# A change to a kernel

A Trainium2 kernel in raw Bass. Each change is traced through the code before it is run; then its result is given, and at the end why.

## The inputs

From the reference program:

~~~python
D_MODEL = 2048
BATCH = 1
SEQ = 256
DEPTH = 1
D_CONV = D_MODEL // 2
CONV_GROUPS = 16
CONV_WIDTH = 3
D_ATTN = D_MODEL - D_CONV
N_HEADS = 8
HEAD_DIM = D_ATTN // N_HEADS
D_MIX = D_CONV + D_ATTN
D_IN = 4 * D_CONV + 4 * D_ATTN
MOBA_BLOCK = 256
MOBA_TOPK = 3
Q_CHUNK = 64
EPS = 1e-6
CTX_LEN = 256
GRID_W = 64
HEAD_DIM_2 = 64
N_Q_HEADS = D_MODEL // (2 * HEAD_DIM_2)
N_KV_HEADS = N_Q_HEADS // 4
ATTN_WIDTH = N_Q_HEADS * HEAD_DIM_2
KV_WIDTH = N_KV_HEADS * HEAD_DIM_2
POOL_WINDOWS = (2, 4, 8, 16)
POOL_GROUPS = len(POOL_WINDOWS)
POOL_WIDTH = D_MODEL - ATTN_WIDTH
POOL_GROUP_DIM = POOL_WIDTH // POOL_GROUPS
MIX_WIDTH = ATTN_WIDTH + POOL_WIDTH
IN_WIDTH = ATTN_WIDTH + 2 * KV_WIDTH + POOL_WIDTH
D_FF = 4 * D_MODEL
WINDOW = 128
BLOCK = 128
ROPE_BASE = 10000.0
N_MOD = 6
NEG_INF = -1e30
_drawn_inputs = setup_inputs
def setup_inputs(seed=0):
    out = dict(first_inputs(seed))
    for name, value in second_inputs(seed + 1).items():
        if name != "x":
            out[name + "_2"] = value
    return out
def setup_inputs(seed=0):
    import zlib
    import numpy as np
    out = dict(_drawn_inputs(seed))
    spreads = {}
    factors = {'ctx_2': 4.045,
     'norm_attn_w_2': 8.0,
     'norm_mlp_w_2': 7.36,
     'attn_sink_2': 8.0,
     'pool_scale_2': 3.065,
     'final_norm_w_2': 2.915}
    for name, (base, spread) in spreads.items():
        noise = np.random.default_rng([zlib.crc32(name.encode()), seed]).standard_normal(out[name].shape)
        drawn = base * np.exp(spread * noise) if base else spread * noise
        out[name] = __import__('jax').numpy.asarray(drawn.astype(out[name].dtype))
    for name, factor in factors.items():
        out[name] = (out[name] * factor).astype(out[name].dtype)
    return out
~~~

## The kernel

This version passes the check below. Parts that the changes do not touch are left out, as marked.

~~~python
from contextlib import ExitStack, contextmanager
import numpy as np
import concourse.bass as bass
from concourse import mybir
ALU = mybir.AluOpType
ACT = mybir.ActivationFunctionType
AX = mybir.AxisListType
F32 = mybir.dt.float32
F32R = mybir.dt.float32r
BF16 = mybir.dt.bfloat16
P = 128
T = 256
D = 2048
KT = D // P
# ... lines 15 to 18 left out
HEADS = 8
CONV_TILES = 8
UNITS_IN, UNITS_OUT = 64, 16
UNITS_KV, UNITS_Q, UNITS_U = 8, 8, 8
MLP_GROUPS = 4
U_OUT1 = UNITS_IN
U_KV = U_OUT1 + UNITS_OUT
U_Q = U_KV + UNITS_KV
U_POOL = U_Q + UNITS_Q
U_OUT2 = U_POOL + UNITS_U
U_MLP = U_OUT2 + UNITS_OUT
UNITS = U_MLP + MLP_GROUPS * 2 * KT
RING = 4
WINDOWS = (2, 4, 8, 16)
PAD = 8
WIDE = 2 * T + 2
VEC = {}
_at = 0
for _name, _n in (("gain1", 16), ("conv_w", 24), ("conv_gain", 8), ("attn_gain", 8), ("q_gain", 1), ("k_gain", 1),
                  ("norm_attn", 16), ("norm_mlp", 16), ("b_ada", 96), ("pool_scale", 8), ("final", 16),
                  ("c", 16), ("c_ctx", 16)):
    VEC[_name] = _at
    _at += _n
NVEC = _at
ADA_TILES = 96
SH_A, SC_A, G_A, SH_M, SC_M, G_M = range(0, ADA_TILES, KT)
# ... lines 45 to 62 stand in the diff
        self.base, self.i, self.per, self.local = {}, None, {}, {}
    def value(self, name, back=0):
        v = self.base.get(name, 0) + self.local.get(name, 0) - back
        if self.i is None or not self.per.get(name, 0):
            return v
        return self.i * self.per[name] + v
    def next(self, name, back=0):
        self.local[name] = self.local.get(name, 0) + 1
        return self.value(name, back)
# ... lines 72 to 76 left out
    def lap(self, eng, n, name):
        self._close()
        per = LAPS.get(name, {})
        with eng.Fori(0, n) as i:
            self.i, self.per = i, per
            yield i
        assert self.local == per, (name, self.local)
        for name, count in per.items():
            self.base[name] = self.base.get(name, 0) + n * count
        self.i, self.per, self.local = None, {}, {}
def program(nc, t_in, out):
    with ExitStack() as ctx:
        def sb(name, shape, dt=F32):
            return ctx.enter_context(nc.sbuf_tensor(name, shape, dt))
        def sem(name):
            return ctx.enter_context(nc.semaphore(name))
        resid = sb("resid", [P, KT, T])
        actA_all = sb("actA", [P, KT * WIDE], F32R)
        actA = actA_all[:, 0:KT * 2 * T].rearrange("p (k n) -> p k n", k=KT)
        actU = actA_all[:].rearrange("p (k n) -> p k n", k=KT)
        actB = sb("actB", [P, KT, 2 * T], F32R)
# ... lines 98 to 101 left out
        vec = sb("vec", [P, NVEC])
        adav = sb("adav", [P, 2, ADA_TILES])
        scale_a = sb("scale_a", [P, 2, KT])
        scale_m = sb("scale_m", [P, KT])
        ident = sb("ident", [P, P])
        ones = sb("ones", [P, P])
# ... lines 108 to 116 left out
        t4 = sb("t4", [P, 4, T])
        sq = sb("sq", [P, 2, T])
        sm = sb("sm", [P, 48])
        W = sb("W", [P, 4096])
# ... lines 121 to 124 left out
        ctx_raw = W[:, 0:1024].rearrange("p (s t) -> p s t", s=4)
# ... lines 126 to 139 left out
        with nc.sbuf_tensor("x_tok", [P, 2, D], F32) as x_tok, nc.sbuf_tensor("ctx_tok", [P, 2, D], F32) as ctx_tok:
            xg = x_tok[:].rearrange("p a (k t) -> p (a k) t", t=T)
        xsq = W[:].rearrange("p (k t) -> p k t", t=T)
        with nc.sbuf_tensor("mix1", [P, 4, 8, T], F32) as mix1:
            pass
        y_attn, z_attn, y_conv, z_conv = (mix1[:, i] for i in range(4))
        with nc.sbuf_tensor("actC", [P, KT, 2 * T], F32R) as actC:
            pass
        with nc.sbuf_tensor("blk2", [P, 8192], F32) as blk2:
# ... lines 149 to 159 left out
        acc = sb("acc", [P, 8192])[:, 0:4096].rearrange("p (k t) -> p k t", k=KT)
        pool_w = ada_raw[:, 0].rearrange("p k n -> p (k n)").rearrange("p (g k n) -> p g k n", g=4, k=2)
        G = [ctx.enter_context(nc.psum_tensor(f"G{i}", [P, 512], F32)) for i in range(2)]
        ADA = ctx.enter_context(nc.psum_tensor("ADA", [P, 512], F32))
        M = ctx.enter_context(nc.psum_tensor("M", [P, 512], F32))
        S = [ctx.enter_context(nc.psum_tensor(f"S{i}", [P, 512], F32)) for i in range(4)]
        BC = M[:, 0:T]
        SUMS = S[1][:, 3 * P:3 * P + 4]
        ROT = M[:, T:2 * T]
        PART = S[0][:, 3 * P:3 * P + 4]
        CTX_BC = S[3][:, T:2 * T]
# ... lines 171 to 179 left out
        hi_done = sem("hi_done")
        lo_done = sem("lo_done")
        w_used = sem("w_used")
        evac_done = sem("evac_done")
# ... lines 184 to 188 left out
        sq_ready = sem("sq_ready")
        sum_ready = sem("sum_ready")
        sum_taken = sem("sum_taken")
        sq_added = sem("sq_added")
# ... lines 193 to 198 left out
        nt_ready = sem("nt_ready")
        nt_hi = sem("nt_hi")
        inA, inB, inC = sem("inA"), sem("inB"), sem("inC")
# ... lines 202 to 206 left out
            "v_turned", "v_copied", "p_turned", "p_copied", "p_copied2"))
        head_ready, head_copied = sem("head_ready"), sem("head_copied")
        qk_ready, z_exp, z_used = sem("qk_ready"), sem("z_exp"), sem("z_used")
        qr_ready = sem("qr_ready")
        rot_ready, rope_done = sem("rot_ready"), sem("rope_done")
# ... lines 212 to 218 stand in the diff
        dve_seq, act_seq = sem("dve_seq"), sem("act_seq")
        block = ctx.enter_context(nc.Block())
        @block.sync
        def _(sp):
            stream, ada_w = t_in["stream"], t_in["w_ada"]
            def place(n):
                unit, half = n // 2, n % 2
                if U_Q <= unit < U_OUT2:
                    s = (unit - U_Q) // 2
                    unit = U_Q + s if (unit - U_Q) % 2 == 0 else U_POOL + 2 * (3 - s // 2) + s % 2
                return 2 * unit + half
            def weight(slot, n, first=False):
                row = place(n) if isinstance(n, int) else sp.snap(n)
                if not first:
                    free = n - 3 if isinstance(n, int) else sp.snap(n - 3)
                    sp.wait_ge(lo_done, free)
                src = stream[row] if isinstance(row, int) else stream[bass.ds(row, 1)].rearrange("a p n -> (a p) n")
                sp.dma_start(raw[:, slot, :], src).then_inc(raw_full[slot], 16)
            sp.dma_start(vec[:], t_in["vec"]).then_inc(vec_in, 16)
            for b in range(4):
                sp.dma_start(resid[:, 4 * b:4 * b + 4, :], t_in["xT"][:, 4 * b:4 * b + 4, :]).then_inc(x_in[b], 16)
# ... lines 240 to 270 left out
            def weights(first, last):
                with sp.Fori(0, 2 * (last - first) // RING) as i:
                    for j in range(RING):
                        weight(j, i * RING + 2 * first + 8 + j)
            def gate_load(k):
                m, g = divmod(k, 4)
                src = ada_w[5 * KT:6 * KT].rearrange("(n m) p (g c) -> m g p n c", m=4, g=4)[m, g]
# ... lines 278 to 299 stand in the diff
            return slice(i + add, i + add + 1) if isinstance(i, int) else bass.ds(i + add if add else i, 1)
        class At:
            def __init__(self, base, per=0, i=0):
                self.base, self.per, self.i = base, per, i
            def unit(self, j, add=0, times=1):
                v = (self.base + j) * times + add
                return v if isinstance(self.i, int) and not self.i else self.i * (self.per * times) + v
            def loads(self, j, half):
                v = self.base // 2 + 2 + (2 * j + half) // 4
                return v if isinstance(self.i, int) and not self.i else self.i * (self.per // 2) + v
        @block.gpsimd
        def _(pool):
# ... lines 312 to 314 left out
            for t in range(2):
                pool.memset(sqsum[:, t * P:(t + 1) * P], 0.0).then_inc(sq_added, 1)
            pool.wait_ge(sq_added, 2)
# ... lines 318 to 348 left out
        def _(pe):
            turn = Turns()
            def half_unit(at, j, half, x, ready=None, ready_base=0, extra=0):
                slot = (2 * j + half) % RING
# ... lines 353 to 355 left out
                bank, wide = G[j % 2][:, 0:T], G[j % 2][:, 0:T + extra]
                for n in range(KT // 2):
# ... lines 358 to 360 left out
                    cols = slice(n * P, (n + 1) * P)
                    pe.matmul(wide, hi[:, slot, cols], x[:, k, 0:T + extra], start=(k == 0), stop=False, skip_group_check=True)
                    pe.matmul(wide, lo[:, slot, cols], x[:, k, 0:T + extra], start=False, stop=False, skip_group_check=True)
                    m = pe.matmul(bank, hi[:, slot, cols], x[:, k, T + extra:2 * T + extra], start=False, stop=(k == KT - 1),
                                  skip_group_check=True)
                m.then_inc(w_used, 1)
            def unit(at, j, x, ready=None, ready_base=0, ada=None):
                half_unit(at, j, 0, x, ready, ready_base)
                if ada is not None:
                    if ada % KT == 0 and ada > 0:
                        ada_turn()
                    else:
                        ada_rows(ada)
                half_unit(at, j, 1, x, ready, ready_base)
                if ada is not None and ada % KT == 0 and ada > 0:
                    ada_rows(ada)
            def pair_unit(at, j, x, ready=None, ready_base=0):
                pe.wait_ge(lo_done, at.unit(j, 2, 2))
                pe.wait_ge(evac_done, at.unit(j, -1))
                bank = G[j % 2]
                for k in range(KT):
                    slot, n = (2 * j + k // 8) % RING, k % 8
# ... lines 383 to 544 left out
            def total_sums(n):
                pe.wait_ge(sq_added, 2 + 16 * n)
                turn.base["sq"] = turn.value("sq") + 16
                token_sums(ssum, wait_sq=False)
# ... lines 549 to 584 left out
            def tile_scores(s):
                pe.wait_ge(qr_ready, turn.next("tile"))
                for t in range(2):
                    for h in range(2):
                        rows = slice(64 * h, 64 * h + 64)
                        bank = S[2 * h + t]
# ... lines 591 to 593 left out
                for t in range(2):
                    for h in range(2):
                        cols = slice(P, T) if t == 0 else slice(0, P)
                        pe.matmul(S[2 * h + t][:, cols], maskb[:, 0], maskb[:, 2 + t], start=False, stop=True,
                                  skip_group_check=True).then_inc(scores_ready, 1)
            def tile_turn():
                for c in ORDER:
                    pe.wait_ge(probs_scaled, turn.next("scaled"))
# ... lines 602 to 604 left out
            def tile_values(s):
                n = turn.next("values")
                pe.wait_ge(p_copied, n * 2 + HEADS)
                pe.wait_ge(p_copied2, n * 2)
                pe.wait_ge(inB, n + (KT - 1))
                pe.wait_ge(rope_done, turn.value("rot"))
                for k in range(4):
                    v = V2 if k < 2 else Vc
                    for h in range(2):
                        g = 128 * s + 64 * h
                        m = pe.matmul(M[64 * h:64 * h + 64, 0:T], v[:, k % 2, g:g + 64], turned[:, h, k, :],
                                      start=(k == 0), stop=(k == 3), tile_position=(0, 64 * h), skip_group_check=True)
                m.then_inc(head_ready, 1)
            def mix(i):
                pe.wait_ge(pooled_ready, i + 1)
                if i == 0:
# ... lines 621 to 639 stand in the diff
                                  skip_group_check=True)
                return m
            turn.base["scaled"] = HEADS
            at = At(U_Q)
            for s in range(8):
                unit(at, 2 * s, actA)
# ... lines 646 to 651 left out
                if s:
                    tile_turn()
                    pe.wait_ge(inB, turn.value("values") + KT)
# ... lines 655 to 660 left out
                if s:
                    tile_values((s - 1) % 2)
                else:
                    pe.wait_ge(v_copied, 12)
                tile_scores(s % 2)
                half_unit(at, 2 * s + 1, 1, actA)
# ... lines 667 to 683 stand in the diff
            def up_unit(at, j):
                half_unit(at, j, 0, actU, extra=2)
                half_unit(at, j, 1, actU, extra=2)
            def up_units(laps, base):
                with turn.lap(pe, laps, "pe mlp") as i:
# ... lines 689 to 694 left out
            def gate_sums():
                pe.wait_ge(gate_taken, KT)
                for m in range(KT):
                    x = pe.matmul(S[0][:, m:m + 1], gate_part[:, m * P:(m + 1) * P], ones[:, 0:1], start=(m == 0), stop=(m == KT - 1),
                                  skip_group_check=True)
                x.then_inc(gate_summed, 1)
            for g in range(MLP_GROUPS):
                base = U_MLP + 2 * KT * g
                if g == MLP_GROUPS - 1:
                    gate_sums()
                if g == 0:
# ... lines 706 to 709 left out
                    half_unit(at, 0, 1, actU, inA, 2 * KT, extra=2)
                    broadcast()
                    up_unit(at, 1)
                    up_units(7, base + 2)
                else:
                    up_units(8, base)
# ... lines 716 to 722 stand in the diff
            turn = Turns()
            def own(event):
                act.wait_ge(event, turn.next(event.name))
            def copy(dst, src):
                return act.activation(dst, src, ACT.Copy)
            def split(at, j, half=1):
                slot = (2 * j + half) % RING
                act.wait_ge(raw_full[slot], at.loads(j, half) * 16)
                act.wait_ge(w_used, at.unit(j, 1 + half, 2))
                copy(hi[:, slot], raw[:, slot]).then_inc(hi_done, 1)
                own(hi_done)
            def evacuated(at, j):
                act.wait_ge(evac_done, at.unit(j, 1))
            def evacuate(at, j, dst, func=ACT.Copy):
                act.wait_ge(w_used, at.unit(j, 2, 2))
                if not (isinstance(at.i, int) and at.base + j < 1):
                    act.wait_ge(evac_done, at.unit(j))
                act.activation(dst, G[j % 2][:, 0:T], func).then_inc(evac_done, 1)
                evacuated(at, j)
            def ada_copy(block):
                act.wait_ge(ada_used, (block + 1) * KT)
                copy(adas, ADA[:]).then_inc(ada_copied, 1)
                own(ada_copied)
# ... lines 746 to 751 stand in the diff
                src = t_in["w_ada"][row] if isinstance(row, int) else t_in["w_ada"][bass.ds(row, 1)].rearrange("a p n -> (a p) n")
                act.dma_start(ada_raw[:, 1].rearrange("p k n -> p (k n)"), src).then_inc(ada_full[1], 16)
            def head_probs():
                act.wait_ge(negmax_ready, turn.next("head"))
                act.activation(P1[:, 0:P], S[0][:, 0:P], ACT.Exp, bias=sm[:, 2:3], scale=sm[:, 4:5], accum_out=sm[:, 6:7])
                act.activation(P1[:, P:3 * P], S[0][:, P:3 * P], ACT.Exp, bias=sm[:, 3:4], scale=sm[:, 5:6],
                               accum_out=sm[:, 7:8]).then_inc(probs_ready, 1)
                own(probs_ready)
            def head_copies():
                act.wait_ge(v_turned, turn.value("head"))
                copy(Vt1, S[2][:, 0:T]).then_inc(v_copied, 1)
                own(v_copied)
                act.wait_ge(p_turned, turn.value("head"))
                copy(PT1, S[1][:, 0:3 * P]).then_inc(p_copied, 1)
                own(p_copied)
            def sums_used():
                n = turn.value("sum")
                if not (isinstance(n, int) and n == 0):
                    act.wait_ge(sum_ready, n)
# ... lines 771 to 812 left out
            def conv_body(n, tail, i, block=None):
# ... lines 814 to 844 left out
                last = i == CONV_TILES - 1
# ... lines 846 to 876 left out
            for t in range(2):
                act.activation(W[:, 0:D], ctx_tok[:, t], ACT.Square, accum_out=ss[:, 2 + t:3 + t]).then_inc(act_seq, 1)
                act.wait_ge(act_seq, turn.next("seq"))
# ... lines 880 to 886 left out
            def square(at, j, src):
                n = turn.next("sqs")
                evacuated(at, j)
                act.wait_ge(sq_added, n)
                act.activation(src[0], src[1], ACT.Square).then_inc(sq_ready, 1)
                own(sq_ready)
            def out_body(at, i, ctx_too):
                for j in range(4):
                    u = slice(i * 4 + j, i * 4 + j + 1) if isinstance(i, int) else bass.ds(i * 4 + j, 1)
# ... lines 896 to 909 stand in the diff
                own(v_copied)
            at = At(U_KV)
            for n in range(UNITS_KV):
                split(at, n, 0)
                if 4 <= n < 6:
                    act.wait_ge(v_turned, 5 + n)
                if n >= 6:
                    act.wait_ge(rope_done, n - 5)
                evacuate(at, n, kcT[:, n] if n < 2 else y2[:, n % 2])
# ... lines 919 to 925 stand in the diff
                    value_copy(Vc[:, :, P:T], 10)
                if n == 7:
                    value_copy(V2[:, :, 0:P], 11)
            def turned_copy(back):
                act.wait_ge(p_turned, turn.next("p_turned", 1) * 2 + HEADS + 1)
                c = back
                copy(turned[:, 0, :, c * P:(c + 1) * P],
                     S[c][:].rearrange("p (k t) -> p k t", k=4)).then_inc(p_copied, 1)
# ... lines 934 to 940 stand in the diff
                own(nt_hi)
            turn.base["values"] = HEADS
            turn.base["tile"] = HEADS
            at = At(U_Q)
            inner = slice(PAD, PAD + T)
            for s in range(8):
# ... lines 947 to 959 left out
                act.wait_ge(negmax_ready, turn.next("tile"))
# ... lines 961 to 986 left out
            for g in range(MLP_GROUPS):
                base = U_MLP + 2 * KT * g
# ... lines 989 to 999 left out
                last = g == MLP_GROUPS - 1
# ... lines 1001 to 1010 left out
        def _(dve):
            turn = Turns()
            turn.base[sq_added.name] = 2
            def own(event):
                dve.wait_ge(event, turn.next(event.name))
            BC3 = BC.rearrange("p (a t) -> p a t", a=1)
            CTX_BC3 = CTX_BC.rearrange("p (a t) -> p a t", a=1)
            def seq(ins):
                ins.then_inc(dve_seq, 1)
                dve.wait_ge(dve_seq, turn.next("seq"))
            def tt(dst, a, b, op):
                return dve.tensor_tensor(dst, a, b, op)
            def split(at, j, half=1):
                slot = (2 * j + half) % RING
                dve.wait_ge(hi_done, at.unit(j, 5 + half, 2))
                tt(lo[:, slot], raw[:, slot], hi[:, slot], ALU.subtract).then_inc(lo_done, 1)
                own(lo_done)
            def summed(at, j):
                dve.wait_ge(w_used, at.unit(j, 2, 2))
                dve.wait_ge(evac_done, at.unit(j))
                return G[j % 2][:, 0:T].rearrange("p (a t) -> p a t", a=1)
            def evacuated(at, j):
                dve.wait_ge(evac_done, at.unit(j, 1))
            def low(dst_hi, dst_lo, src, done, tiles=1):
                dve.wait_ge(nt_hi, turn.next("nt"))
                tt(dst_lo, src, dst_hi, ALU.subtract).then_inc(done, tiles)
# ... lines 1037 to 1042 stand in the diff
                    ins = dve.tensor_scalar(diag[:, t * P:(t + 1) * P], ident[:], rr[:, cols + t:cols + t + 1], None, ALU.mult)
                ins.then_inc(diag_ready, 1)
                own(diag_ready)
            def mean_square(src, n, width=2):
                dve.tensor_scalar(ms[:, 0:width], src, 1.0 / n, EPS, ALU.mult, ALU.add).then_inc(ms_ready, 1)
                own(ms_ready)
            def take_sums(dst, src, add=True):
                dve.wait_ge(sum_ready, turn.next("sum"))
                if add:
                    tt(dst, dst, src, ALU.add).then_inc(sum_taken, 1)
                    own(sum_taken)
                else:
                    dve.tensor_copy(dst, src).then_inc(sum_taken, 1)
                    own(sum_taken)
# ... lines 1057 to 1071 stand in the diff
            def silu(dst):
                dve.wait_ge(z_exp, turn.next("z"))
                seq(dve.tensor_scalar(ze, ze, 1.0, None, ALU.add))
                seq(dve.reciprocal(ze, ze))
                tt(dst, yz.rearrange("p (a t) -> p a t", a=1), ze.rearrange("p (a t) -> p a t", a=1),
                   ALU.mult).then_inc(z_used, 1)
            def ada_add(n, block):
                dve.wait_ge(ada_summed, n + 1)
                both = ADA[:, 0:32].rearrange("p (g m r) -> p r m g", m=4, r=2)
                tiles = slice(block * KT, (block + 1) * KT)
                for r in range(2):
                    ins = tt(adav[:, r, tiles].rearrange("p (m g) -> p m g", m=4), both[:, r],
                             col("b_ada", block * KT, KT).rearrange("p (m g) -> p m g", m=4), ALU.add)
                ins.then_inc(ada_added, 1)
# ... lines 1086 to 1117 left out
            def attended(i):
                seq(dve.scalar_tensor_tensor(z_attn[:, i], y_attn[:, i], col("attn_gain", i), z_attn[:, i], ALU.mult, ALU.mult))
# ... lines 1120 to 1155 left out
            def conv_body(j):
                at, tail, last = At(4 * HEADS + 4 * j), j == 0, j == CONV_TILES - 1
# ... lines 1158 to 1209 left out
            def lo_first(n):
                dve.wait_ge(hi_done, n + 1)
                tt(lo[:, n], raw[:, n], hi[:, n], ALU.subtract).then_inc(lo_done, 1)
                own(lo_done)
            def x_normed(b):
                tiles = slice(4 * b, 4 * b + 4)
                tt(xg[:, tiles], xg[:, tiles], BC3.to_broadcast([P, 4, T]), ALU.mult).then_inc(nt_ready, 1)
                own(nt_ready)
            def x_low(b):
                tiles = slice(4 * b, 4 * b + 4)
# ... lines 1220 to 1224 left out
            for r in range(2):
                tt(cpad[:, :, 6 + r], col("c", KT * r, KT), sm[:, KT * r:KT * (r + 1)], ALU.mult).then_inc(c_ready, 1)
                own(c_ready)
            for b in range(4):
                dve.wait_ge(x_in[b], 16)
# ... lines 1230 to 1241 stand in the diff
            x_low(0)
            x_low(1)
            x_normed(2)
            x_normed(3)
# ... lines 1246 to 1260 left out
            dve.wait_ge(sum_taken, turn.value("sum"))
# ... lines 1262 to 1272 left out
            tt(t4[:, 3:4], t4[:, 2:3], t4[:, 1:2], ALU.mult).then_inc(nt_ready, 1)
            own(nt_ready)
            def add_squares(s):
                dve.wait_ge(sq_ready, turn.next("sqs") + 2 * HEADS + CONV_TILES)
                tt(sqsum[:], sqsum[:], sq[:, s], ALU.add).then_inc(sq_added, 1)
# ... lines 1278 to 1284 left out
            def out_lap(at, i, first=False):
                for j in range(4):
                    u = bass.ds(i * 4 + j, 1) if not isinstance(i, int) else slice(i * 4 + j, i * 4 + j + 1)
                    if j == 0 and first:
                        low(actB[:, 15:16, 0:T], actB[:, 15:16, T:2 * T], t4[:, 3:4], inB)
                    split(at, j, 0)
                    if j == 0 and first:
                        modulation_ready()
                    if j == 3 and first:
# ... lines 1294 to 1305 stand in the diff
                out_lap(At(U_OUT1 + 4, 4, i), i + 1)
            part_add(7)
            take_sums(ss[:, 8:10], SUMS[:, 0:2], add=False)
            dve.wait_ge(sum_taken, turn.value("sum"))
# ... lines 1310 to 1312 left out
            def scaled_rope(y, dst, done=None):
                dve.wait_ge(rot_ready, turn.next("rot"))
                seq(tt(t2b, y, rope[:, 0], ALU.mult))
                tt(t2a, ROT, rope[:, 1], ALU.mult).then_inc(rope_done, 1)
                own(rope_done)
                dve.wait_ge(rope_done, turn.value("rot"))
                ins = tt(dst, t2a, t2b, ALU.add)
                if done is not None:
                    ins.then_inc(done, 1)
# ... lines 1322 to 1334 left out
            def tile_softmax(s):
                for c in ORDER:
                    dve.wait_ge(scores_ready, turn.next("scores") + HEADS)
                    ins = dve.reduce_max(sm[:, c:c + 1], S[c][:], AX.X)
# ... lines 1339 to 1351 left out
            def window(i):
                g = 3 - i
                w = WINDOWS[g]
                if i:
                    dve.wait_ge(pool_ready, i)
                for m in range(2):
                    src, bufs, width, length = upad2[:, m], (wsA, wsB), 1, T + 2 * PAD
                    while width < w:
                        length -= width
                        dst = bufs[0]
                        seq(tt(dst[:, 0:length], src[:, 0:length], src[:, width:width + length], ALU.add))
                        src, bufs, width = dst, bufs[::-1], 2 * width
# ... lines 1364 to 1366 left out
                    ins = tt(pooled[:, m], other[:, 0:T], upad2[:, m, inner], ALU.subtract)
                    if m == 0:
                        seq(ins)
                ins.then_inc(pooled_ready, 1)
                own(pooled_ready)
            def pool_out(i):
# ... lines 1373 to 1380 stand in the diff
                    low(actB[:, k, 0:T], actB[:, k, T:2 * T], t4[:, m], inP)
            def turned_copies():
                for t in range(2):
                    dve.wait_ge(p_turned, turn.next("p_turned") * 2 + HEADS)
# ... lines 1385 to 1387 left out
            def attended(n):
                k = n // 2 + 4 * (n % 2)
                low(actB[:, k, 0:T], actB[:, k, T:2 * T], M[:, 0:T], inB)
# ... lines 1391 to 1412 left out
                    pool_out(min(s - 4, 2))
                tile_scale()
                split(at, 2 * s + 1)
            pool_low(2)
# ... lines 1417 to 1428 stand in the diff
            own(shift_ready)
            turn.base["inA"] = 2 * KT - turn.local.get("inA", 0)
            with turn.lap(dve, 4, "dve w_out_2") as i:
                at = At(U_OUT2, 4, i)
                for j in range(4):
                    u = bass.ds(i * 4 + j, 1)
                    split(at, j, 0)
                    dve.scalar_tensor_tensor(resid[:, u], summed(at, j), adav[:, 0, bass.ds(i * 4 + G_A + j, 1)],
                                             resid[:, u], ALU.mult, ALU.add).then_inc(evac_done, 1)
                    split(at, j)
                    dve.wait_ge(x_hi, turn.next("x_hi"))
                    dve.scalar_tensor_tensor(actU[:, u, T + 2:], resid[:, u], scale_m[:, u], actU[:, u, 0:T], ALU.mult,
                                             ALU.subtract).then_inc(inA, 1)
# ... lines 1442 to 1444 left out
            dve.wait_ge(sum_taken, turn.value("sum"))
# ... lines 1446 to 1448 left out
            dve.wait_ge(bc_ready, turn.value("norm"))
            seq(dve.tensor_copy(rstd_bc, BC))
            for g in range(MLP_GROUPS):
                base = U_MLP + 2 * KT * g
                with turn.lap(dve, 8, "dve up") as i:
                    for j in range(2):
                        at, u = At(base, 2, i), bass.ds(i * 2 + j, 1)
                        split(at, j, 0)
                        summed(at, j)
                        dve.reduce_sum(sm[:, 40 + j:41 + j], G[j % 2][:, T:T + 2], AX.X)
                        tt(scaled[:, j], G[j % 2][:, 0:T], rstd_bc, ALU.mult).then_inc(evac_done, 1)
                        split(at, j)
# ... lines 1461 to 1482 stand in the diff
                    if g == 0:
                        dve.wait_ge(gate_zero, 1)
                    with turn.lap(dve, 4, "dve gate down") as i:
                        for j in range(4):
                            down(At(base + KT, 4, i), j, bass.ds(i * 4 + j, 1), True, None)
                            if j % 2:
                                slot = j // 2
                                dve.wait_ge(gate_full[slot], i * 16 + 16 * (4 * g + 1))
                                dve.scalar_tensor_tensor(gate_part, ada_raw[:, slot].rearrange("p k n -> p (k n)"),
                                                         gate_c[:, bass.ds(i * 76 + (8 * 38 * g + 38 * slot + 6), 1)], gate_part,
                                                         ALU.mult, ALU.add).then_inc(gate_taken, 1)
                                own(gate_taken)
                elif g < MLP_GROUPS - 1:
                    with turn.lap(dve, 8, "dve down") as i:
                        for j in range(2):
                            down(At(base + KT, 2, i), j, bass.ds(i * 2 + j, 1), True, None)
                else:
                    dve.wait_ge(gate_summed, 1)
                    seq(tt(adav[:, 0, G_M:G_M + KT], S[0][:, 0:KT], col("b_ada", 5 * KT, KT), ALU.add))
# ... lines 1502 to 1518 stand in the diff
    w = w.reshape(2, KT // 2, P, n, P).transpose(3, 0, 2, 1, 4)
    return w.reshape(2 * n, P, HALF)
def _interleave(*parts):
    n = parts[0].shape[0] // 2
# ... lines 1523 to 1548 left out
def kernel(**inputs):
# ... lines 1550 to 1556 left out
    w_out = a["w_out"][0]
    w_out = np.concatenate([w_out[1024:], w_out[:1024]])
# ... lines 1559 to 1565 left out
    up, down = a["w_mlp_up_2"][0], a["w_mlp_down_2"][0]
# ... lines 1567 to 1573 left out
    vec = np.concatenate([_tiles(a["norm_gain"][0]), conv_w, _tiles(a["conv_out_gain"][0]), _tiles(a["attn_out_gain"][0]),
# ... lines 1575 to 1597 left out
~~~

## The check

Each version is built for the chip and then run in the instruction-level simulator with its race detector on. The run must end, and the outputs must be finite and agree with the reference within bounds. A version can fail by a data race, a semaphore race, a deadlock, NaN or inf, wrong values, a read of memory that it has not written, or a refusal by the build. The simulator fills memory that was never written with NaN and refuses most reads of bytes that still belong to an earlier tile. The race detector takes semaphore waits and drains, with what follows from them, as order. Queue order serves between TensorE's matmuls and transposes, except in the row-tile case below; on another engine it does not order a compute instruction's write after an earlier compute instruction's read, whatever the distance. It also counts as data races, when nothing orders them, two engines on one PSUM bank and 32-partition quadrant, reads included; two matmuls from different row tiles of one tiling mode into one bank and quadrant; and two Pool instructions in which different Q7 cores both read or both write the same 16 partitions, the cores being counted from each operand's start partition. A wait on an engine's compute instruction covers its earlier compute instructions. Most reads of SBUF or PSUM bytes last written under another tensor's name are refused, padding included.

## Change 1, to the kernel above

~~~diff
--- before.py
+++ after.py
@@ -45,18 +45,17 @@
 SCALE_LOADS = {U_KV + 2: 1, U_KV + 3: 1, U_KV + 4: 1, U_KV + 5: 1, U_KV + 6: 1, U_KV + 7: 2,
                U_Q: 2, U_Q + 1: 2, U_Q + 2: 2, U_Q + 3: 1}
 LAPS = {
-    "act w_out": {"nt": 4, "nt_hi": 4, "sqs": 4, "sq_ready": 4, "hi_done": 8},
     "act q": {"p_turned": 4, "p_copied": 4, "hi_done": 4, "values": 2, "nt_hi": 2, "tile": 2, "es_ready": 2, "probs_ready": 8},
     "act up": {"relu_done": 2, "nt_hi": 2, "hi_done": 4},
     "act down": {"hi_done": 4},
     "act last down": {"hi_done": 4, "sqs": 2, "sq_ready": 2},
-    "dve w_out": {"seq": 4, "nt_ready": 4, "lo_done": 8, "nt": 4, "inC": 4, "sqs": 4, "sq_added": 4},
+    "dve w_out": {"nt_ready": 4, "lo_done": 8, "nt": 4, "inC": 4, "sqs": 4, "sq_added": 4},
     "dve q": {"p_turned": 4, "p_copied2": 4, "rot": 2, "seq": 14, "rope_done": 2, "qr_ready": 2, "nt": 2, "inB": 2, "scores": 8, "negmax_ready": 2, "lo_done": 4, "tile": 2, "probs_scaled": 8},
     "dve w_out_2": {"lo_done": 8, "sqs": 4, "sq_added": 4, "x_hi": 4, "inA": 4},
     "dve up": {"relu_done": 2, "seq": 2, "lo_done": 4, "nt": 2, "inB": 2},
     "dve down": {"seq": 2, "lo_done": 4},
     "dve gate down": {"seq": 4, "lo_done": 8, "gate_taken": 2},
-    "dve last down": {"seq": 4, "lo_done": 4, "sqs": 2, "sq_added": 2},
+    "dve last down": {"seq": 6, "lo_done": 4, "sqs": 2, "sq_added": 2},
 }
 class Turns:
     def __init__(self):
@@ -212,7 +211,7 @@
         pooled_ready, pool_ready = sem("pooled_ready"), sem("pool_ready")
         sink_ready, acc_zero = sem("sink_ready"), sem("acc_zero")
         x_hi, shift_hi, shift_ready, relu_done = sem("x_hi"), sem("shift_hi"), sem("shift_ready"), sem("relu_done")
-        inP = sem("inP")
+        inP, pool_taken = sem("inP"), sem("pool_taken")
         gate_zero, gate_taken, gate_summed = (sem(n) for n in ("gate_zero", "gate_taken", "gate_summed"))
         gate_full = [sem(f"gate_full{i}") for i in range(2)]
         out_ready, out_sent = sem("out_ready"), sem("out_sent")
@@ -278,22 +277,24 @@
                 if k > 1:
                     sp.wait_ge(gate_taken, 1 * (k - 1))
                 sp.dma_start(ada_raw[:, k % 2], src).then_inc(gate_full[k % 2], 16)
-            at = U_OUT2
+            weights(U_OUT2, U_MLP)
+            sp.wait_ge(pool_ready, 4)
+            gate_load(0)
+            weights(U_MLP, U_MLP + 4)
+            gate_load(1)
+            at = U_MLP + 4
             for g in range(2):
                 weights(at, U_MLP + 2 * KT * g + KT)
-                if g == 0:
-                    sp.wait_ge(pool_ready, 4)
-                    gate_load(0)
                 for i in range(8):
-                    if 8 * g + i + 1 < KT:
-                        gate_load(8 * g + i + 1)
                     at = U_MLP + 2 * KT * g + KT + 2 * i
-                    for n in range(2 * at + 8, 2 * at + 12):
-                        weight(n % RING, n)
+                    for n in range(4):
+                        weight(n, 2 * at + 8 + n)
+                        if n == 1 and 1 < 8 * g + i + 1 < KT:
+                            gate_load(8 * g + i + 1)
                 at += 2
             weights(at, UNITS - 4)
             for i in range(4):
-                sp.wait_ge(out_ready, 4 * i + 4)
+                sp.wait_ge(out_ready, i + 1)
                 sp.dma_start(out[:, 4 * i:4 * i + 4, :], resid[:, 4 * i:4 * i + 4, :]).then_inc(out_sent, 16)
             sp.wait_ge(out_sent, 64)
         def one(i, add=0):
@@ -621,19 +622,20 @@
                     pe.wait_ge(pool_in, 16)
                     pe.wait_ge(ada_added, 2 + 1)
                 else:
-                    pe.wait_ge(inP, 2 * i)
+                    pe.wait_ge(pool_taken, 2 * i)
                 for m in range(2):
                     for k in range(2):
                         x = pe.matmul(ADA[:, m * T:(m + 1) * T], pool_w[:, 3 - i, k, m * P:(m + 1) * P], pooled[:, k, :],
                                       start=(m == 0 and k == 0), stop=(m == 1 and k == 1), skip_group_check=True)
                 x.then_inc(pool_ready, 1)
-            def tiles_of(bank, ks, first=False, last=False):
+            def tiles_of(n, ks, first=False, last=False):
+                bank = G[n % 2][:, 0:T]
                 for k in ks:
                     if k < 8:
                         pe.wait_ge(inB, KT + (8 if k == 7 else 7))
                     else:
                         pe.wait_ge(inP, 2 * (3 - (k - 8) // 2) + k % 2 + 1)
-                    slot, cols = k // 8, slice(k % 8 * P, (k % 8 + 1) * P)
+                    slot, cols = 2 * n + k // 8, slice(k % 8 * P, (k % 8 + 1) * P)
                     pe.matmul(bank, hi[:, slot, cols], actB[:, k, 0:T], start=(first and k == ks[0]), stop=False, skip_group_check=True)
                     pe.matmul(bank, lo[:, slot, cols], actB[:, k, 0:T], start=False, stop=False, skip_group_check=True)
                     m = pe.matmul(bank, hi[:, slot, cols], actB[:, k, T:2 * T], start=False, stop=(last and k == ks[-1]),
@@ -667,17 +669,22 @@
                 if s < 2:
                     ada_rows(2 * KT + 9 + 4 * s)
                     ada_rows(2 * KT + 10 + 4 * s)
-            at, bank = At(U_OUT2), G[0][:, 0:T]
+            at = At(U_OUT2)
             pe.wait_ge(lo_done, at.unit(0, 2, 2))
             pe.wait_ge(evac_done, U_OUT2 - 1)
-            tiles_of(bank, (0, 1, 2, 3, 4, 5, 6, 14, 15, 12, 13), first=True)
+            tiles_of(0, (0, 1, 2, 3, 4, 5, 6, 14, 15, 12, 13), first=True)
             tile_turn()
-            tiles_of(bank, (10, 11))
+            tiles_of(0, (10, 11))
+            tile_values(1)
+            pe.wait_ge(lo_done, at.unit(1, 2, 2))
+            pe.wait_ge(evac_done, U_OUT2)
+            tiles_of(1, (0, 1, 2, 3), first=True)
             mix(3)
-            tile_values(1)
-            tiles_of(bank, (7,)).then_inc(w_used, 1)
-            tiles_of(bank, (8, 9), last=True).then_inc(w_used, 1)
-            unit(at, 1, actB)
+            tiles_of(1, (4, 5, 6, 14, 15, 12, 13, 10, 11))
+            tiles_of(0, (7,)).then_inc(w_used, 1)
+            tiles_of(1, (7,))
+            tiles_of(0, (8, 9), last=True).then_inc(w_used, 2)
+            tiles_of(1, (8, 9), last=True).then_inc(w_used, 1)
             with turn.lap(pe, (UNITS_OUT - 2) // 2, "pe w_out_2") as i:
                 for j in range(2):
                     unit(At(U_OUT2 + 2, 2, i), j, actB)
@@ -716,7 +723,14 @@
                 pair_unit(At(base + KT), 0, actB, inB, KT * (1 + g) + 8)
                 pair_unit(At(base + KT), 1, actB)
                 pair_units(7, base + KT + 2, actB)
-            total_sums(3)
+            pe.wait_ge(sq_added, 1 + 16 * 3)
+            pe.wait_ge(sum_taken, turn.next("sum", 1))
+            for c in range(2):
+                pe.matmul(SUMS[:, c:c + 1], ssum[c], ones[:, 0:1], start=(c == 0), stop=False, skip_group_check=True)
+            pe.wait_ge(sq_ready, 2 * HEADS + CONV_TILES + 48)
+            for c in range(2):
+                m = pe.matmul(SUMS[:, c:c + 1], ss1[c], ones[:, 0:1], start=False, stop=(c == 1), skip_group_check=True)
+            m.then_inc(sum_ready, 1)
             broadcast()
         @block.scalar
         def _(act):
@@ -746,6 +760,10 @@
             def high(dst, src):
                 act.wait_ge(nt_ready, turn.next("nt"))
                 copy(dst, src).then_inc(nt_hi, 1)
+                own(nt_hi)
+            def shifted_high(dst, src, shift):
+                act.wait_ge(nt_ready, turn.next("nt"))
+                act.activation(dst, src, ACT.Identity, bias=shift).then_inc(nt_hi, 1)
                 own(nt_hi)
             def part_load(n, row):
                 act.wait_ge(ada_taken, n)
@@ -896,14 +914,14 @@
                     split(at, j, 0)
                     split(at, j)
                     if ctx_too:
-                        high(actC[:, u, 0:T], t4[:, 3:4])
+                        shifted_high(actC[:, u, 0:T], t4[:, 3:4], adav[:, 1, u])
                     if not ctx_too:
                         evacuated(at, j)
                         act.activation(actU[:, u, 0:T], resid[:, u], ACT.Copy, scale=scale_m[:, u]).then_inc(x_hi, 1)
                         own(x_hi)
                     square(at, j, (sq[:, j % 2:j % 2 + 1], resid[:, u]))
-            with turn.lap(act, 4, "act w_out") as i:
-                out_body(At(U_OUT1, 4, i), i, True)
+            for i in range(4):
+                out_body(At(U_OUT1 + 4 * i), i, True)
             def value_copy(dst, count):
                 act.wait_ge(v_turned, count)
                 copy(dst, S[2][:, 0:T].rearrange("p (t n) -> p t n", t=2)).then_inc(v_copied, 1)
@@ -919,7 +937,7 @@
                 split(at, n)
                 if n < 4:
                     for k in range(4 * n, 4 * n + 4):
-                        high(actA[:, k, 0:T], t4[:, k % 4])
+                        shifted_high(actA[:, k, 0:T], t4[:, k % 4], adav[:, 0, SH_A + k:SH_A + k + 1])
                 if n == 3:
                     value_copy(Vc[:, :, 0:P], 9)
                 if n == 4:
@@ -934,7 +952,9 @@
                 own(p_copied)
             def pool_high(i):
                 for m in range(2):
-                    high(actB[:, 8 + 2 * (3 - i) + m, 0:T], t4[:, m])
+                    act.wait_ge(pool_taken, 2 * i + m + 1)
+                    copy(actB[:, 8 + 2 * (3 - i) + m, 0:T], t4[:, m]).then_inc(nt_hi, 1)
+                    own(nt_hi)
             def attended(n):
                 act.wait_ge(head_ready, turn.next("values"))
                 copy(actB[:, n // 2 + 4 * (n % 2), 0:T], M[:, 0:T]).then_inc(nt_hi, 1)
@@ -1037,6 +1057,10 @@
                 for _ in range(tiles):
                     n = turn.next(done.name)
                 dve.wait_ge(done, n)
+            def shifted_low(dst_hi, dst_lo, src, shift, done):
+                dve.wait_ge(nt_hi, turn.next("nt"))
+                dve.scalar_tensor_tensor(dst_lo, src, shift, dst_hi, ALU.add, ALU.subtract).then_inc(done, 1)
+                own(done)
             def diagonal(cols):
                 dve.wait_ge(rstd_ready, turn.next("norm"))
                 for t in range(2):
@@ -1057,15 +1081,13 @@
             def norm_tiles(first, n, gain, shift, src=resid):
                 for k in range(first, first + n):
                     ins = dve.scalar_tensor_tensor(t4[:, k % 4], src[:, k], gain(k), BC, ALU.mult, ALU.mult)
+                    ins.then_inc(nt_ready, 1)
+                    own(nt_ready)
+                for k in range(first, first + n):
                     if shift is None:
-                        ins.then_inc(nt_ready, 1)
-                        own(nt_ready)
+                        low(actA[:, k, 0:T], actA[:, k, T:2 * T], t4[:, k % 4], inA)
                     else:
-                        seq(ins)
-                        dve.tensor_scalar(t4[:, k % 4], t4[:, k % 4], shift(k), None, ALU.add).then_inc(nt_ready, 1)
-                        own(nt_ready)
-                for k in range(first, first + n):
-                    low(actA[:, k, 0:T], actA[:, k, T:2 * T], t4[:, k % 4], inA)
+                        shifted_low(actA[:, k, 0:T], actA[:, k, T:2 * T], t4[:, k % 4], shift(k), inA)
             def col(name, k=0, n=1):
                 a = VEC[name]
                 return vec[:, a + k:a + k + n] if isinstance(k, int) else vec[:, bass.ds(k + a, n)]
@@ -1230,12 +1252,12 @@
                 for k in range(4 * b, 4 * b + 4):
                     ins = dve.tensor_scalar(xg[:, k], resid[:, k], col("gain1", k), None, ALU.mult)
             seq(ins)
-            lo_first(0)
             dve.wait_ge(x_summed, 1)
             mean_square(SUMS[:, 0:2], D)
-            lo_first(1)
+            lo_first(0)
             dve.wait_ge(small_in, 32)
             diagonal(0)
+            lo_first(1)
             dve.wait_ge(bc_ready, 1)
             x_normed(0)
             x_normed(1)
@@ -1294,12 +1316,11 @@
                         part_take(2 * KT - 1)
                     tt(resid[:, u], resid[:, u], summed(at, j), ALU.add).then_inc(evac_done, 1)
                     dve.wait_ge(ctx_full[j], i * 16 + 16)
-                    seq(dve.scalar_tensor_tensor(t4[:, 2:3], ctx_raw[:, j:j + 1], scale_a[:, 1, u], CTX_BC3, ALU.mult, ALU.mult))
-                    dve.tensor_scalar(t4[:, 3:4], t4[:, 2:3], adav[:, 1, u], None,
-                                      ALU.add).then_inc(nt_ready, 1)
+                    dve.scalar_tensor_tensor(t4[:, 3:4], ctx_raw[:, j:j + 1], scale_a[:, 1, u], CTX_BC3, ALU.mult,
+                                             ALU.mult).then_inc(nt_ready, 1)
                     own(nt_ready)
                     split(at, j)
-                    low(actC[:, u, 0:T], actC[:, u, T:2 * T], t4[:, 3:4], inC)
+                    shifted_low(actC[:, u, 0:T], actC[:, u, T:2 * T], t4[:, 3:4], adav[:, 1, u], inC)
                     add_squares(j % 2)
             out_lap(At(U_OUT1), 0, True)
             with turn.lap(dve, 3, "dve w_out") as i:
@@ -1373,8 +1394,8 @@
                 dve.wait_ge(pool_ready, i + 1)
                 for m in range(2):
                     dve.tensor_scalar(t4[:, m], ADA[:, m * T:(m + 1) * T], col("pool_scale", 2 * (3 - i) + m), None,
-                                      ALU.mult).then_inc(nt_ready, 1)
-                    own(nt_ready)
+                                      ALU.mult).then_inc(pool_taken, 1)
+                    own(pool_taken)
             def pool_low(i):
                 for m in range(2):
                     k = 8 + 2 * (3 - i) + m
@@ -1417,12 +1438,12 @@
             turned_copies()
             evacuated(at, 15)
             window(3)
+            attended(7)
             pool_out(3)
-            attended(7)
-            pool_low(3)
             dve.scalar_tensor_tensor(scale_m[:], adav[:, 0, SC_M:SC_M + KT], 1.0, col("norm_mlp", 0, KT), ALU.add,
                                      ALU.mult).then_inc(scale_ready, 1)
             own(scale_ready)
+            pool_low(3)
             dve.wait_ge(shift_hi, 1)
             tt(actU[:, :, T + 1:T + 2], adav[:, 0, SH_M:SH_M + KT].rearrange("p (k a) -> p k a", a=1), actU[:, :, T:T + 1],
                ALU.subtract).then_inc(shift_ready, 1)
@@ -1461,22 +1482,24 @@
                         dve.wait_ge(relu_done, turn.next("relu_done"))
                         seq(tt(t4[:, 2 + j], t4[:, j], t4[:, j], ALU.mult))
                         low(actB[:, u, 0:T], actB[:, u, T:2 * T], t4[:, 2 + j:3 + j], inB)
-                def down(at, j, u, splits, gate):
+                def down(at, j, u, splits, gate, final=None, last=False):
                     if splits:
                         split(at, j, 0)
                     second = G[j % 2][:, T:2 * T].rearrange("p (a t) -> p a t", a=1)
+                    if gate is not None:
+                        seq(dve.scalar_tensor_tensor(resid[:, u], acc[:, u], gate, resid[:, u], ALU.mult, ALU.add))
                     if gate is None:
                         seq(tt(acc[:, u], acc[:, u], summed(at, j), ALU.add))
                         tt(acc[:, u], acc[:, u], second, ALU.add).then_inc(evac_done, 1)
                     else:
-                        seq(tt(t4[:, j:j + 1], acc[:, u], summed(at, j), ALU.add))
-                        seq(tt(t4[:, 2 + j:3 + j], t4[:, j:j + 1], second, ALU.add))
-                        dve.scalar_tensor_tensor(resid[:, u], t4[:, 2 + j:3 + j], gate, resid[:, u], ALU.mult,
+                        seq(dve.scalar_tensor_tensor(resid[:, u], summed(at, j), gate, resid[:, u], ALU.mult, ALU.add))
+                        dve.scalar_tensor_tensor(resid[:, u], second, gate, resid[:, u], ALU.mult,
                                                  ALU.add).then_inc(evac_done, 1)
                     if splits:
                         split(at, j)
-                    if gate is not None:
+                    if gate is not None and not last:
                         add_squares(j)
+                        seq(dve.tensor_scalar(resid[:, u], resid[:, u], final, None, ALU.mult))
                 if g == 0:
                     dve.wait_ge(acc_zero, 1)
                 if g < 2:
@@ -1502,17 +1525,20 @@
                     with turn.lap(dve, 7, "dve last down") as i:
                         for j in range(2):
                             down(At(base + KT, 2, i), j, bass.ds(i * 2 + j, 1), True,
-                                 adav[:, 0, bass.ds(i * 2 + G_M + j, 1)])
+                                 adav[:, 0, bass.ds(i * 2 + G_M + j, 1)], vec[:, bass.ds(i * 2 + VEC["final"] + j, 1)])
                     for j in range(2):
                         k = KT - 2 + j
-                        down(At(UNITS - 2), j, slice(k, k + 1), False, adav[:, 0, G_M + k:G_M + k + 1])
+                        down(At(UNITS - 2), j, slice(k, k + 1), False, adav[:, 0, G_M + k:G_M + k + 1],
+                             col("final", k), j == 1)
             take_sums(ss[:, 8:10], SUMS[:, 0:2], add=False)
             dve.wait_ge(sum_taken, turn.value("sum"))
             mean_square(ss[:, 8:10], D)
+            seq(dve.tensor_scalar(resid[:, KT - 1], resid[:, KT - 1], col("final", KT - 1), None, ALU.mult))
             diagonal(0)
             dve.wait_ge(bc_ready, turn.value("norm"))
-            for k in range(KT):
-                dve.scalar_tensor_tensor(resid[:, k], resid[:, k], col("final", k), BC, ALU.mult, ALU.mult).then_inc(out_ready, 1)
+            for b in range(4):
+                tiles = slice(4 * b, 4 * b + 4)
+                tt(resid[:, tiles], resid[:, tiles], BC3.to_broadcast([P, 4, T]), ALU.mult).then_inc(out_ready, 1)
                 own(out_ready)
 def _units(w):
     n = w.shape[1] // P
~~~

### Trace

**Step 1, the hunks in order.**
- LAPS: "act w_out" goes, `seq` leaves "dve w_out", "dve last down" seq goes 4→6.
- Semaphore `pool_taken` is new.
- SP: gate loads into `ada_raw` are moved among the weight rows; out stores wait `i + 1`.
- PE `mix` waits `pool_taken`; `tiles_of` takes a unit number (G[0]/G[1], slots 2n and 2n+1); units 0 and 1 of U_OUT2 are interleaved; `w_used` gets +2 once.
- PE final sums: `ssum` and then `ss1` into SUMS (S[1]).
- ACT `shifted_high` for actC and actA; w_out loop unrolled; `pool_high` waits `pool_taken`.
- DVE: `shifted_low`, `norm_tiles`, start order of `lo_first`, `out_lap`, `pool_out`, order of the tail, `down`, and the final scaling by four tiles.

**Step 2, lap counts.** In `out_lap` each j had one `seq`, four per lap; it is now gone, so no `seq` key matches. `down` with a gate now issues three `seq`: acc, summed, final. Two j give 6, as written. `sqs` and `sq_added` remain 2 inside the lap, since `last` is False there. ACT's w_out runs with integer i: `At(U_OUT1 + 4*i)` gives `unit` base+4i+j and `loads` base//2+2i, the same values as `At(U_OUT1, 4, i)`. Locals now stay open until the next lap's `_close`, but `value` adds base and local. The direct assignments shown afterwards are to "values" and "tile", which have no printed use before that point.

**Step 3, is the shift read after it is written, and is t4 safe?** DVE writes `adav` in `ada_add`, calls `modulation_ready()` and later increments `nt_ready`. ACT waits `nt_ready` before reading bias `adav[:, 1, u]`, a [P,1] operand. A wait covers DVE's earlier instructions. The result is fma(t4, 1, shift), and `shifted_low` computes (t4 + shift) − hi, the matching remainder. DVE waits `nt_hi`, then owns `inC`, before it rewrites t4[:,3]; ACT's read is finished. `norm_tiles` has four t4 slots and four `own(done)` waits before reuse. These hold.

**Step 4, SP rows.** `weights(U_OUT2, U_MLP)` covers rows 2·U_OUT2+8 to 2·U_MLP+7 in 8 trips. Then come 2 trips to row 2·U_MLP+15 and 6 trips up to unit U_MLP+16, so no row is lost or repeated. `at` stays even, so 2·at+8 falls on slot 0. Gate loads: 0 and 1 early; g=0 gives k=2..8 for i=1..7; g=1 gives 9..15; 16 is excluded. Load k waits `gate_taken` k−1, meaning gate k−2 was consumed, at down unit 2(k−2)+1.

Middle trip i=3: k=4 waits 3, consumed in unit 5. SP stands behind row 2·at+9, which needs `lo_done` 2·at+6, reached in unit 6. It is already met. Gate 4 is needed in unit 9, well afterwards. k=9 waits 8, met at the end of the g=0 down units. `ada_raw[:,0]` holds pool_w until `pool_ready` 4, which is waited before load 0.

**Step 5, mix and the pool semaphores.** Mix i overwrites ADA after `pool_taken` 2i, incremented by the two DVE reads of ADA in `pool_out(i-1)`. `pooled` is rewritten only after `pool_ready` i. Pool steps left both nt_ready and ACT's "nt" count equally; `nt_hi` is still raised once per tile, so DVE's "nt" is unchanged. For t4[:,m], `pool_low(2)` waits `nt_hi` before `pool_out(3)` writes. The ACT tail is left out, but DVE's lows keep the order attended(7), then pool 3, as before.

**Step 6, can the interleaved units deadlock or collide?** PE's order is unit 0 partial, tile_turn, k=10,11, tile_values(1), unit 1 k=0..3, mix(3), unit 1 rest, then the 7s and the 8,9s. Unit 1 waits `lo_done` 2(U_OUT2+1)+2, covering row 2·U_OUT2+3. That row is split by DVE in `split(at, 2*s+1)` at s=7, before the tail. It waits `evac_done` U_OUT2, so ACT has left G[1].

DVE goes window(3) → attended(7) → pool_out(3). Attended needs tile_values(1), which is ahead of mix(3); mix(3) needs window(3) and `pool_taken` 6, both free of later PE work. Then `pool_out(3)` feeds `pool_high(3)` and `pool_low(3)`, giving inP 7 and 8 for k=8,9. There is no cycle.

`w_used`: after unit 0 k=7 it is 2U+1, slot 0 finished. The +2 gives 2U+3 after unit 1 k=7 and unit 0 k=8,9, so slots 1 and 2 are finished. The last gives 2U+4, slot 3. ACT's `1 + half` waits match. Is an increment of 2 legal on an engine? `low` already offers `then_inc(done, tiles)`; the Trainium skill overview says "compute semaphores by 1", yet `sq_added`-like counts do not settle a larger step. The passing call for `inA`/`shift` with tiles above one is not printed, so this remains a small doubt and not a finding. Each accumulation group has its own bank and one start, at k=0.

**Step 7, final sums.** `sq_added` is 2 + 32 + 15 = 49 once the last add is skipped; PE waits `1 + 16*3` = 49. ACT's square 48 waits `sq_added` 48, reachable. Its `sq_ready` is 16+8+48 = 72, the number PE waits. Square j=1 writes sq[:,1]; the definition of `ss1` is left out, and the name is consistent with its two halves. In S[1] the start at c=0 clears the bank's bits. Column 1 overwrites and sets its bits, then ss1 adds in both columns, as the Trainium skill's PSUM page describes.

**Step 8, down and output.** resid += acc·gate, + first·gate, + second·gate equals the earlier sum. Each instruction has one PSUM input. Does scaling by `final` spoil the squares? `add_squares(j)` waits ACT's `sq_ready` for that tile first. Tile 15 is scaled after `take_sums`, which follows `sum_ready` and hence `sq_ready` 72. `evac_done` → ACT square → DVE wait also orders the write before the scaling. Acc from group 2 was incremented on `evac_done` and waited on many times since. Four `out_ready` increments match SP's 1..4, and `BC3.to_broadcast([P, 4, T])` is the form used in `x_normed`.

**Step 9, the start.** `lo_first(0)` now follows `mean_square`, and `lo_first(1)` follows `diagonal(0)`. A cycle would need x_summed, small_in or rstd to depend on `lo_done`. ACT's hi copies do not wait on lo. The SP lines that issue small_in are left out; printed `weight` needs `lo_done` 1 only for row 4, and 2 for row 5. Nothing printed closes a loop.

**Step 10, forecast.** No fault is established. The riskiest new access is PE's read of `ss1`, closed by `pe.wait_ge(sq_ready, 2 * HEADS + CONV_TILES + 48)`; next is slot 2's reuse, closed by the +2 standing after `tiles_of(1, (7,))`. What remains is unseen definitions and the startup lines. A pass is expected.

Verdict before the run: it passes the check (chance of passing: 85 in 100).

### Result

The version passed the check. It also gave the right result on a Trainium2 chip.

## Why change 1 passed

A near version deadlocked:

~~~text
DeadlockException: Deadlock detected!
simulate(): machine quiescent with 19 timeline(s) still parked — deadlock:
  The program has branches, so an instruction said to be still to come may never run.
  Core 0: PE is stuck at I-9079 (Matmult, kernel.py:733): sq_ready (Sem135) is 72 and must be >= 96. Everything found on this core that adds to it has run; ACT I-11846 (Activation, kernel.py:910) is the last in program order.
  Core 0: PL is stuck at I-1079 (TensorTensor, kernel.py:323): ms_ready (Sem142) is 14 and must be >= 15. DVE I-15489 (TensorScalarPtr, kernel.py:1072) would add 1, but comes 2 instructions after I-15486, where DVE is stuck.
[cut]
~~~

From that version to this one:

~~~diff
--- before.py
+++ after.py
@@ -725,9 +725,8 @@
                 pair_units(7, base + KT + 2, actB)
             pe.wait_ge(sq_added, 1 + 16 * 3)
-            turn.base["sq"] = turn.value("sq") + 15
             pe.wait_ge(sum_taken, turn.next("sum", 1))
             for c in range(2):
                 pe.matmul(SUMS[:, c:c + 1], ssum[c], ones[:, 0:1], start=(c == 0), stop=False, skip_group_check=True)
-            pe.wait_ge(sq_ready, turn.next("sq"))
+            pe.wait_ge(sq_ready, 2 * HEADS + CONV_TILES + 48)
             for c in range(2):
                 m = pe.matmul(SUMS[:, c:c + 1], ss1[c], ones[:, 0:1], start=False, stop=(c == 1), skip_group_check=True)
~~~

The likeliest break is the final sum. The last square is no longer added by DVE, so PE must see it straight from ACT before it reads `ss1`. The line that keeps this right is `pe.wait_ge(sq_ready, 2 * HEADS + CONV_TILES + 48)`: 16 + 8 + 48 = 72.

The near version waited on `turn.next("sq")` after adding 15 to the base. Its message says `sq_ready` is 72 and must be >= 96, and that everything found that adds to it has run. So the counter stood at 80 before the +15 and +1, which is 24 above the 56 squares that had come before this group. That 24 equals `2 * HEADS + CONV_TILES`; it was likely counted twice in the turn's bookkeeping. The stuck Pool instruction waits for `ms_ready` 15 behind a parked DVE, likely in `take_sums`.

The rule comes from the code and the message: a wait may ask for no more than the increments that exist. The first wait, `sq_added` 1 + 48 = 49, is met by 2 + 16 + 16 + 15 = 49. The product is then consistent: ACT's square 48 needs only `sq_added` 48.

The trace in hindsight. The forecast was right. Step 7 decided it: 49 increments of `sq_added` (2 memsets and 47 adds) and 16 + 8 + 48 = 72 squares, the latter being the very value of `sq_ready` that the near version's message reports.

Step 8 is false in "Each instruction has one PSUM input": the first, `acc[:, u], gate, resid[:, u]`, has none, so the count is at most one.

The result settles the doubt in step 6 about `then_inc(w_used, 2)`: it was accepted by the build and ran correctly on the chip. Steps 7 (definition of `ss1`), 9 (the `small_in` loads) and 6 (ACT's tail) rested on left-out lines.

To carry over. When one consumer stops going through a shared counter and waits on the producer directly, count the producer's real increments to the end and compare them with the wait's number, not with a running counter whose base other code has set.
